# A change to a kernel

A Trainium2 kernel in raw Bass. Each change is traced through the code before it is run; then its result is given, and at the end why.

## The inputs

From the reference program:

~~~python
D_MODEL = 1024
BATCH = 1
SEQ = 1024
DEPTH = 1
DEC_BATCH = 8
DEC_SEQ = 4
PAST_LEN = 2048
PAGE_SIZE = 128
HEAD_DIM = 64
MIX_WIDTH = D_MODEL
DIFF_HEADS = MIX_WIDTH // (4 * HEAD_DIM)
DIFF_WIDTH = DIFF_HEADS * 2 * HEAD_DIM
DIL_WIDTH = MIX_WIDTH - DIFF_WIDTH
DIL_HEADS = DIL_WIDTH // HEAD_DIM
DIL_CONFIGS = ((128, 1), (512, 4), (2048, 16))
MAX_WINDOW = max(w for w, _ in DIL_CONFIGS)
PROJ_WIDTH = 3 * DIFF_WIDTH + 3 * DIL_WIDTH
ROPE_THETA = 10000.0
ATTN_SCALE = HEAD_DIM ** -0.5
Q_BLOCK = 128
N_KEYS = 128
N_EXPERTS = N_KEYS * N_KEYS
PEER_HEADS = 8
PEER_QDIM = 256
PEER_TOPK = 16
PEER_BLOCK = 128
NORM_EPS = 1e-6
SUBLN_EPS = 1e-5
NEG_INF = -1e30
kernel_name = "hymba_diffattn_dilated_peer_adaln_step"
_drawn_inputs = setup_inputs
def setup_inputs(seed: int = 0) -> dict:
    key = jax.random.key(seed)
    ks = jax.random.split(key, 24)
    f32 = jnp.float32
    n_pages = PAST_LEN // PAGE_SIZE
    n_used = DEC_BATCH * n_pages
    n_pool = n_used + max(1, n_used // 4)
    win_buf = min(MAX_WINDOW, PAST_LEN)
    def nrm(k, shape, s=1.0):
        return jax.random.normal(k, shape, f32) * s
    page_table = jax.random.permutation(ks[6], n_pool)[:n_used].reshape(DEC_BATCH, n_pages).astype(jnp.int32)
    return {
        "x_prompt": nrm(ks[0], (BATCH, SEQ, D_MODEL)),
        "x_sample": nrm(ks[1], (DEC_BATCH, DEC_SEQ, D_MODEL)),
        "cache_k_diff": nrm(ks[2], (DEPTH, n_pool, PAGE_SIZE, DIFF_HEADS, 2 * HEAD_DIM)),
        "cache_v_diff": nrm(ks[3], (DEPTH, n_pool, PAGE_SIZE, DIFF_HEADS, 2 * HEAD_DIM)),
        "state_k_win": nrm(ks[4], (DEPTH, DEC_BATCH, win_buf, DIL_HEADS, HEAD_DIM)),
        "state_v_win": nrm(ks[5], (DEPTH, DEC_BATCH, win_buf, DIL_HEADS, HEAD_DIM)),
        "page_table": page_table,
        "c_prompt": nrm(ks[7], (BATCH, D_MODEL)),
        "c_sample": nrm(ks[8], (DEC_BATCH, D_MODEL)),
        "ada_w": nrm(ks[9], (DEPTH, D_MODEL, 6 * D_MODEL), D_MODEL ** -0.5),
        "ada_b": nrm(ks[10], (DEPTH, 6 * D_MODEL), 0.01),
        "norm_attn_g": 1.0 + nrm(ks[11], (DEPTH, D_MODEL), 0.01),
        "norm_ffn_g": 1.0 + nrm(ks[12], (DEPTH, D_MODEL), 0.01),
        "w_in": nrm(ks[13], (DEPTH, D_MODEL, PROJ_WIDTH), D_MODEL ** -0.5),
        "w_o": nrm(ks[14], (DEPTH, MIX_WIDTH, D_MODEL), MIX_WIDTH ** -0.5),
        "diff_lambda": nrm(ks[15], (DEPTH, 4, HEAD_DIM), 0.1),
        "diff_subln_g": 1.0 + nrm(ks[16], (DEPTH, 2 * HEAD_DIM), 0.01),
        "peer_wq": nrm(ks[17], (DEPTH, D_MODEL, PEER_HEADS * PEER_QDIM), D_MODEL ** -0.5),
        "peer_keys": nrm(ks[18], (DEPTH, PEER_HEADS, 2, N_KEYS, PEER_QDIM // 2), (PEER_QDIM // 2) ** -0.5),
        "peer_u": nrm(ks[19], (DEPTH, N_EXPERTS, D_MODEL), D_MODEL ** -0.5),
        "peer_v": nrm(ks[20], (DEPTH, N_EXPERTS, D_MODEL), PEER_HEADS ** -0.5),
        "final_norm_g": 1.0 + nrm(ks[21], (D_MODEL,), 0.01),
    }
def setup_inputs(seed=0):
    import zlib
    import numpy as np
    out = dict(_drawn_inputs(seed))
    spreads = {}
    factors = {'ada_b': 3.217,
     'norm_attn_g': 6.442,
     'norm_ffn_g': 23.991,
     'diff_subln_g': 38.915,
     'final_norm_g': 29.862}
    for name, (base, spread) in spreads.items():
        noise = np.random.default_rng([zlib.crc32(name.encode()), seed]).standard_normal(out[name].shape)
        drawn = base * np.exp(spread * noise) if base else spread * noise
        out[name] = __import__('jax').numpy.asarray(drawn.astype(out[name].dtype))
    for name, factor in factors.items():
        out[name] = (out[name] * factor).astype(out[name].dtype)
    return out
~~~

## The kernel

This version passes the check below. Parts that the changes do not touch are left out, as marked.

~~~python
import math
from contextlib import ExitStack
import concourse.bass as bass
import numpy as np
from concourse import mybir
ACT = mybir.ActivationFunctionType
ALU = mybir.AluOpType
AX = mybir.AxisListType
F32 = mybir.dt.float32
F32R = mybir.dt.float32r
U32 = mybir.dt.uint32
I32 = mybir.dt.int32
ds = bass.ds
P = 128
D = 1024
KC = D // P
TP = 1024
NT = TP // P
NSEQ, SQ = 8, 4
TS = NSEQ * SQ
T = TP + TS
GROUP = 512
PROJ = 6 * GROUP
# ... lines 24 to 33 left out
NK = 128
PH = 8
TOPK = 16
NHC = 2 * PH
SHIFT1, SCALE1, GATE1, SHIFT2, SCALE2, GATE2 = range(6)
ND = 5
DT = ND * P
NBD, WD = 2, DT // 2
# ... lines 42 to 46 left out
        self.sem, self.base, self.n, self.per = nc.alloc_semaphore(name), 0, 0, 0
# ... lines 48 to 50 left out
        self.start, self.n, self.per = self.now(), 0, per
# ... lines 52 to 61 left out
def host_tables():
# ... lines 63 to 75 left out
    row, part = np.arange(P) % SQ, np.arange(P) // TS
# ... lines 77 to 93 left out
def project(nc, io, keep):
# ... lines 95 to 99 left out
    HALF = KC // 2
    PHASES = 3
    BLOCKS = NMOD // PHASES
# ... lines 103 to 106 left out
    with ExitStack() as ctx:
        def sb(name, shape, dt=F32):
            return ctx.enter_context(nc.sbuf_tensor(name, shape, dt))
# ... lines 110 to 191 left out
        with nc.Block() as block:
            @block.sync
            def _(sp):
# ... lines 195 to 214 left out
                def store(n):
# ... lines 216 to 221 left out
                    if i < NT:
                        sp.dma_start(io["s_proj"][i * P:(i + 1) * P, g * GROUP:(g + 1) * GROUP], src).then_inc(stored[u], 16)
# ... lines 224 to 226 left out
                    else:
                        sp.dma_start(io["s_proj"][TP:T, g * GROUP:(g + 1) * GROUP], src).then_inc(stored[u], 16)
# ... lines 229 to 255 left out
                sp.dma_start(rope[P - TS:P, NT], io["t_rope"][TP:T]).then_inc(rope_in, 16)
# ... lines 257 to 279 left out
            def _(act):
                def split_w(m):
# ... lines 282 to 286 left out
                    nc.scalar.activation(whi[:, gi % 2, half * HALF:(half + 1) * HALF],
                                         raw[:, n % RAW].rearrange("p (k n) -> p k n", k=HALF), ACT.Copy).then_inc(whi_done, 1)
                def row(phase):
                    act.wait_ge(ada_used, KC * (phase + 1))
                    if phase:
                        act.wait_ge(row_turned, phase)
                        act.wait_ge(late_lo, 1)
                    nc.scalar.activation(mrow[:], pM[:], ACT.Copy).then_inc(row_out, 1)
# ... lines 295 to 316 left out
                nc.scalar.activation(hi[:, :, TP:T], late, ACT.Copy).then_inc(late_hi, 1)
                for m in range(2, 4):
                    split_w(m)
                for n in range(UNITS):
# ... lines 321 to 325 left out
                    for phase in range(1, PHASES):
                        if n == ADA_AT[phase] + KC:
                            row(phase)
# ... lines 329 to 332 left out
            def _(pe):
# ... lines 334 to 351 left out
                def unit(n):
# ... lines 353 to 362 left out
                    cols = slice(i * P, (i + 1) * P) if i < NT else slice(T - P, T)
                    for k in range(KC):
# ... lines 365 to 368 left out
                        mm = split_product(nc, pj[:, n % BANKS], hi[:, k, cols], lo[:, k, cols], whi[:, gi % 2, k],
# ... lines 370 to 398 left out
            def _(v):
# ... lines 400 to 425 left out
                def late_columns():
# ... lines 427 to 430 left out
                    step(v, dve, nc.vector.tensor_tensor(seqs(late), seqs(xT[:, :, TP:T]), each(gs1[:, :, 1:NCOND]),
                                                         ALU.mult))
                    step(v, dve, nc.vector.tensor_tensor(late, late,
                                                         rstd[:, TP:T].unsqueeze(1).to_broadcast([P, KC, TS]), ALU.mult))
# ... lines 435 to 439 left out
                    nc.vector.tensor_tensor(lo[:, :, TP:T], late, hi[:, :, TP:T], ALU.subtract).then_inc(late_lo, 1)
# ... lines 441 to 478 left out
                nc.vector.tensor_scalar(rstd[:].rearrange("p (b w) -> p b w", b=NBK), pj[:, 0:NBK, 0:W], 1.0 / D, EPS,
# ... lines 480 to 500 left out
            def _(pool):
                def low_w(m):
# ... lines 503 to 505 left out
                    ks_of = slice(half * HALF, (half + 1) * HALF)
                    nc.gpsimd.tensor_tensor(wlo[:, gi % 2, ks_of], raw[:, n % RAW].rearrange("p (k n) -> p k n", k=HALF),
# ... lines 508 to 515 left out
def copy_window(eng, io, t, j):
# ... lines 517 to 519 left out
    return eng.dma_start(new[:, ds(j * n, n)], old[:, ds(j * n + SQ * GROUP, n)])
def load_pages(sp, io, keep, b):
    for p in range(PAGES):
        page = sp.value_load(keep.pages[0:1, b * PAGES + p:b * PAGES + p + 1], min_val=0,
                             max_val=io["kv_pages"].shape[0] - 1)
        sp.dma_start(keep.kv0[:, p], io["kv_pages"][ds(page, 1)].rearrange("a p n -> (a p) n")).then_inc(keep.kv0_in, 16)
def prompt_attn(nc, io, keep):
# ... lines 527 to 531 left out
    with ExitStack() as ctx:
        def sb(name, shape, dt=F32):
            return ctx.enter_context(nc.sbuf_tensor(name, shape, dt))
# ... lines 535 to 538 left out
        S = sb("a_S", [P, LEAD, 2, TP])
# ... lines 540 to 562 left out
        view = io["s_proj"][0:TP, :].rearrange("(i p) (g n) -> p i g n", p=P, g=6)
# ... lines 564 to 577 left out
        with nc.Block() as block:
            @block.sync
            def _(sp):
                sp.dma_start(bias[:], io["t_prompt_bias"]).then_inc(bias_in, 16)
                sp.dma_start(keep.pages[:], io["page_table"].rearrange("b g -> (b g)").unsqueeze(0)).then_inc(pages_in, 16)
                for j in range(CHUNKS):
                    g, c, u = j // CH, j % CH, j % 2
                    cols = slice(c * P, (c + 1) * P)
                    if j >= 2:
                        sp.wait_ge(turned, fill_qk[j - 2, 3] + 1)
                    for t in range(2):
                        sp.dma_start(qk[:, u, t], view[:, :, 3 * g + t, cols]).then_inc(qk_in[u], 16)
                    if j >= 2:
                        sp.wait_ge(mixed, NB * (j - 1))
                    sp.dma_start(vv[:, u], view[:, :, 3 * g + 2, cols]).then_inc(v_in[u], 16)
# ... lines 593 to 749 left out
W = T // NBK
# ... lines 751 to 753 left out
def sample_attn(nc, io, keep):
# ... lines 755 to 760 left out
    with ExitStack() as ctx:
        def sb(name, shape, dt=F32):
            return ctx.enter_context(nc.sbuf_tensor(name, shape, dt))
# ... lines 764 to 770 left out
        S = sb("s_S", [P, SW])
# ... lines 772 to 817 left out
        with nc.Block() as block:
            @block.sync
            def _(sp):
                sp.dma_start(new, io["s_proj"][TP:T, :]).then_inc(small_in, 16)
# ... lines 822 to 832 left out
            def _(pool):
                nc.gpsimd.memset(qd[:], 0.0).then_inc(zeroed, 1)
                for b in range(NSEQ):
                    for g in range(2):
                        if b or g:
                            pool.wait_ge(mixed, 2 * b + g)
                        pool.dma_start(vnew[:], io["s_proj"][TP + SQ * b:TP + SQ * (b + 1), (2 + 3 * g) * GROUP:
# ... lines 840 to 904 left out
            def _(v):
# ... lines 906 to 954 left out
                for c in range(CH):
                    first, last = ((2 * c + s) * SQ for s in range(2))
                    late = keep.OT[:, c, TP:T].rearrange("p (j b q) -> p j b q", j=4, b=2)
# ... lines 958 to 960 left out
                    for s in range(2):
                        rows = slice(HD * s, HD * s + HD)
                        at = (2 * c + s) * SQ
                        nc.vector.tensor_copy(keep.OT[rows, CH + c, TP:T].rearrange("p (j b q) -> p j b q", j=4, b=2),
# ... lines 965 to 980 left out
def mix_out(nc, io, keep):
    BLOCKS = (slice(DT, T), slice(0, WD), slice(WD, DT))
# ... lines 983 to 988 left out
    with ExitStack() as ctx:
        def sb(name, shape, dt=F32):
            return ctx.enter_context(nc.sbuf_tensor(name, shape, dt))
# ... lines 992 to 999 left out
        hr = sb("o_hr", [P, GP + 1, D])
        sub = sb("o_sub", [P, 1])
        room = hr[:].rearrange("p g d -> p (g d)")
        hsq = room[:, 0:2 * T].rearrange("p (u t) -> p u t", u=2)
        hrs = room[:, 2 * T:3 * T]
# ... lines 1005 to 1049 left out
        with nc.Block() as block:
            @block.sync
            def _(sp):
# ... lines 1053 to 1069 left out
                for b in range(NBL):
                    sp.wait_ge(added, KC * (b + 1))
                    for n in (0, CH):
                        sp.dma_start(io["s_x"][:, n:n + CH, BLOCKS[b]], keep.OT[:, place(n):place(n) + CH, BLOCKS[b]]
# ... lines 1074 to 1081 left out
            def _(act):
                def head_hi(j):
# ... lines 1084 to 1086 left out
                    nc.scalar.activation(keep.hi_g[:, c], keep.OT[:, c, DT:T], ACT.Copy)
                    nc.scalar.activation(keep.hi_d[:, c], keep.OT[:, c, 0:DT], ACT.Copy).then_inc(ohi_done, 1)
# ... lines 1089 to 1108 left out
                def rows_away(k):
                    act.wait_ge(h_turned, k + 1)
                    cols = slice(k * P, (k + 1) * P)
                    pt = pB[:, bank_of(k)].rearrange("p (g n) -> p g n", n=P)
                    nc.scalar.activation(hr[:, 0:GP, cols], pt[:, 0:GP], ACT.Copy)
                    nc.scalar.activation(hr[0:TS, GP, cols], pt[0:TS, GP], ACT.Copy).then_inc(h_rows, 1)
# ... lines 1115 to 1149 left out
            def _(pool):
                def head_lo(j):
                    c = HEADS[j]
                    pool.wait_ge(ohi_done, j + 1)
                    nc.gpsimd.tensor_tensor(keep.lo_g[:, c], keep.OT[:, c, DT:T], keep.hi_g[:, c], ALU.subtract)
                    nc.gpsimd.tensor_tensor(keep.lo_d[:, c], keep.OT[:, c, 0:DT], keep.hi_d[:, c], ALU.subtract
# ... lines 1156 to 1228 left out
            def _(v):
                def add(m):
                    b, n = m // KC, m % KC
                    gate = keep.mod[:, GATE1 * KC + n]
                    row = keep.OT[:, place(n)]
                    v.wait_ge(mixed, m + 1)
                    if b == 0:
# ... lines 1236 to 1238 left out
                        nc.vector.tensor_tensor(row[:, TP:T], row[:, TP:T], late[:, n], ALU.add)
                    cols = slice(BLOCKS[b].start, BLOCKS[b].start + own(b))
                    nc.vector.scalar_tensor_tensor(out=row[:, cols], in0=pj[:, m % BANKS, 0:own(b)], scalar=gate[:, 0:1],
                                                   in1=row[:, cols], op0=ALU.mult, op1=ALU.add).then_inc(added, 1)
                def scaled(b, k):
# ... lines 1244 to 1248 left out
                    cols = slice(BLOCKS[b].start, BLOCKS[b].start + own(b))
                    nc.vector.scalar_tensor_tensor(out=part[:, m % 2, 0:own(b)], in0=keep.OT[:, place(k), cols],
# ... lines 1251 to 1260 left out
                def late_columns():
# ... lines 1262 to 1265 left out
                    for n in (0, CH):
                        x = nc.vector.tensor_tensor(seqs(late[:, n:n + CH]), seqs(keep.OT[:, place(n):place(n) + CH, TP:T]),
# ... lines 1268 to 1291 left out
                for b in range(NBL):
                    v.wait_ge(summed, KC * (b + 1))
                    nc.vector.tensor_scalar(rstd[:, 0:width(b)], pB[:, b, 0:width(b)], 1.0 / D, EPS, ALU.mult, ALU.add
# ... lines 1295 to 1314 left out
def peer_route(nc, io, keep):
    HALF = P // 2
# ... lines 1317 to 1323 left out
    ORDER = list(range(ND)) + [NT] + list(range(ND, NT))
    PLACE = {i: n for n, i in enumerate(ORDER)}
    SPOTS, OPEN = 32, 25
    LATE = len(ORDER) - ND
    spread_at = -(-ND // LATE) * NGT
    EXPS = tuple(NHC + 3 + 3 * i for i in range(ND))
    TURNS = (NHC + 5, NHC + 9)
    def rows_before(spot):
        return ND * NGT * spot // (SPOTS * LATE)
    WIDE = (GTK, DT)
    PER_TILE = WIN_SHARES // (ND - 1)
    COPY_EVERY = -(-NGT // PER_TILE)
    assert PER_TILE * (ND - 1) == WIN_SHARES and -(-NGT // COPY_EVERY) == PER_TILE
    with ExitStack() as ctx:
        def sb(name, shape, dt=F32):
            return ctx.enter_context(nc.sbuf_tensor(name, shape, dt))
        room = keep.OT[:].rearrange("p k t -> p (k t)")
        s, rest = (room[:, n * NHC * NK:(n + 1) * NHC * NK].rearrange("p (c n) -> p c n", n=NK) for n in range(2))
        hot1, hot2 = (room[:, n * NHC * NK:(n + 1) * NHC * NK].rearrange("p (s t n) -> p s t n", s=SLOTS, t=GT)
                      for n in range(2, 4))
        top = room[:, 4 * NHC * NK:4 * NHC * NK + NHC * TOPK].rearrange("p (c k) -> p c k", c=NHC)
# ... lines 1345 to 1355 left out
        off = sb("r_off", [P, 2, 2, NK])
# ... lines 1357 to 1360 left out
        G = sb("r_G", [P, 2, NK, HALF])
        spare = G[:].rearrange("p h i t -> p (h i t)")
        wq = spare[:, 0:2 * D].rearrange("p (u k n) -> p u k n", u=2, k=KC)
        keysT = spare[:, 2 * D:2 * D + NHC * NK].rearrange("p (c n) -> p c n", c=NHC)
        at0 = 2 * D + NHC * NK
        qT = spare[:, at0:at0 + 2 * DT].rearrange("p (u t) -> p u t", u=2)
        S = spare[:, at0 + 2 * DT:at0 + 4 * DT].rearrange("p (u i n) -> p u i n", u=2, i=ND)
        left = spare[:, at0 + 4 * DT:at0 + 5 * DT].rearrange("p (i n) -> p i n", i=ND)
        kept = spare[:, NK * HALF:NK * HALF + 2 * ND * NHC * TOPK].rearrange("p (w i n) -> p w i n", w=2, i=ND)
        at1 = NK * HALF + 2 * ND * NHC * TOPK
        picks = spare[:, at1:at1 + ND * 3 * PH * TOPK].rearrange("p (i n k) -> p i n k", i=ND, n=3)
        tops, ats = (kept[:, w].rearrange("p i (c k) -> p i c k", c=NHC) for w in range(2))
        pp = ctx.enter_context(nc.psum_tensor("r_pp", [P, 512], F32))
        pG = ctx.enter_context(nc.psum_tensor("r_pG", [P, SLOTS, GT, NK], F32))
        pS = ctx.enter_context(nc.psum_tensor("q_pS", [P, 3, 4, NK], F32))
# ... lines 1376 to 1394 left out
        hot2_done = nc.alloc_semaphore("r_hot2_done")
        off_done = nc.alloc_semaphore("r_off_done")
        last_done = nc.alloc_semaphore("r_last_done")
        spread = nc.alloc_semaphore("r_spread")
        g_out = nc.alloc_semaphore("r_g_out")
        g_stored = keep.g_stored
# ... lines 1401 to 1407 stand in the diff
            return picks[:, i] if i < ND else pick_late[:]
        def turned_at(i):
            banks = [pp[:]] + [pS[:, n].rearrange("p t n -> p (t n)") for n in (2, 0, 1)]
            return banks[i % len(banks)]
        def width(i):
            return P if i < NT else TS
        with nc.Block() as block:
            @block.sync
            def _(sp):
                def weights(x):
                    sp.dma_start(wq[:, x % 2], io["wq_t"][x % NHC]).then_inc(wq_in[x % 2], 16)
                def load(n):
                    i = ORDER[ND + n]
                    if n:
                        sp.wait_ge(s_used, n)
                    sp.dma_start(s[0:width(i)], io["s_s"][i * P:i * P + width(i)]).then_inc(s_in, 16)
# ... lines 1424 to 1426 left out
                for x in range(2 * NHC):
# ... lines 1428 to 1431 left out
                    if x >= NHC:
                        sp.wait_ge(s_out, x + 1)
                        sp.dma_start(io["s_s"][DT:TP, c].rearrange("(i p) n -> p i n", p=P), S[:, x % 2, 0:GP]
                                     ).then_inc(s_stored[x % 2], 16)
                        sp.dma_start(io["s_s"][TP:T, c], S[0:TS, x % 2, GP]).then_inc(s_stored[x % 2], 16)
                for u in range(2):
                    sp.wait_ge(s_stored[u], stores(2 * NHC - 2 + u))
# ... lines 1439 to 1445 stand in the diff
                        load(i + 1)
                    store(i)
            @block.vector
            def _(v):
                def rows(i, g):
                    pickT = pickTs[:, i % 2]
# ... lines 1452 to 1459 left out
                def firsts(x):
                    v.wait_ge(s_out, x + 1)
                    for lo in (0, BEST):
                        for i in range(ND):
                            y = nc.vector.max(tops[:, i, x, lo:lo + BEST], (left if lo else S[:, x % 2])[:, i])
                        step(v, dve, y)
                        for i in range(ND):
# ... lines 1467 to 1475 left out
                def search(i, between):
                    w, n = width(i), PLACE[i] - ND
                    v.wait_ge(s_in, 16 * n + 16)
                    for lo in (0, BEST):
                        src = s if lo == 0 else rest
# ... lines 1481 to 1485 left out
                        for c in range(NHC):
                            x = nc.vector.max_index(at[0:w, c, lo:lo + BEST], top[0:w, c, lo:lo + BEST], src[0:w, c])
                            if lo == 0:
                                x = nc.vector.match_replace(rest[0:w, c], top[0:w, c, 0:BEST], s[0:w, c], -3e38)
# ... lines 1490 to 1497 left out
                def join(i, top, at, atf, between):
# ... lines 1499 to 1510 left out
                    other = rest.rearrange("p c n -> p (c n)").rearrange("p (h n) -> p h n", h=PH)
# ... lines 1512 to 1564 left out
                def gather_list(i):
                    w, t = width(i), i - ND
# ... lines 1567 to 1569 left out
                    x = nc.vector.scalar_tensor_tensor(out=idx, in0=pick[0:w, 0], scalar=float(NK), in1=pick[0:w, 1],
# ... lines 1571 to 1595 left out
                for i in range(ND):
# ... lines 1597 to 1606 left out
                for i in ORDER[ND:]:
                    search(i, between)
                    gather_list(i)
                assert spots[0] == SPOTS * LATE and made[0] == ND * NGT
            @block.scalar
            def _(act):
# ... lines 1613 to 1625 left out
                def queries_away(x):
# ... lines 1627 to 1629 left out
                    if x < NHC:
                        nc.scalar.activation(qT[:, x % 2].rearrange("p (b w) -> p b w", b=NBD), pq[:, x % 2, :, 0:WD],
# ... lines 1632 to 1662 left out
                def leave(i, g):
                    h, at = g // GROUPS, GT * (g % GROUPS)
                    act.wait_ge(spread, NGT * i + g + 1)
                    if i:
                        act.wait_ge(g_stored[h], 16 * i)
                    elif g == GROUPS:
                        act.wait_ge(pick_turned, ND)
                    nc.scalar.activation(G[:, h, :, at:at + GT], pG[:, g % SLOTS].rearrange("p t i -> p i t"),
# ... lines 1671 to 1673 left out
                for i in range(ND):
                    for g in range(NGT):
                        for n in range(LATE):
                            if NGT * i + g == rows_before(SPOTS * n + OPEN):
                                exps(ORDER[ND + n])
                        leave(i, g)
                        ahead = NGT * i + g + SLOTS
                        if ahead < ND * NGT:
                            make(ahead // NGT, ahead % NGT)
                        if i < ND - 1 and g % COPY_EVERY == 0:
                            copy_window(act, io, "k", PER_TILE * i + g // COPY_EVERY).then_inc(keep.win_out, 16)
                    if NGT * (i + 1) == spread_at:
                        act.wait_ge(sample_done, 2)
                        for n in range(P // TS):
                            cols = slice(n * TS, (n + 1) * TS)
                            act.dma_start(keep.g_w[cols, GP * P:STEPS], keep.s_w[:, cols]).then_inc(keep.spread_out, 16)
            @block.gpsimd
            def _(pool):
# ... lines 1692 to 1699 left out
                for i in range(ND):
# ... lines 1701 to 1717 left out
                    if NGT * (i + 1) == spread_at:
                        pool.wait_ge(sample_done, 1)
                        for n in range(P // TS):
                            cols = slice(n * TS, (n + 1) * TS)
                            pool.dma_start(keep.g_idx[cols, GP * P:STEPS], keep.s_idx[:, cols]).then_inc(keep.idx_out, 16)
            @block.tensor
            def _(pe):
                def queries(x):
# ... lines 1726 to 1733 left out
                    else:
                        for b in range(NBD):
                            cols = slice(b * WD, (b + 1) * WD)
                            for k in range(KC):
                                mm = split_product(nc, pq[:, u, b, 0:WD], wh[:, u, k], wl[:, u, k], keep.hi_d[:, k, cols],
                                                   keep.lo_d[:, k, cols], k == 0, k == KC - 1)
                    mm.then_inc(queried, 1)
                def scores(x):
# ... lines 1742 to 1747 left out
                    for i in range(ND if x < NHC else GP + 1):
# ... lines 1749 to 1765 left out
                for i in range(ND):
                    for g in range(NGT):
# ... lines 1768 to 1781 left out
                        if i == 0 and g == 2 * SLOTS:
                            pe.wait_ge(pick_out, 1)
                            turn(ND - 1)
CQ = 4
NQ = NK // CQ
DOTS = CQ * NBD
OUTS = NBD * KC
RING = 4
SUMS = 2
def peer_experts(nc, io, keep):
    with ExitStack() as ctx:
        def sb(name, shape, dt=F32):
            return ctx.enter_context(nc.sbuf_tensor(name, shape, dt))
        uu = sb("e_u", [P, 2, KC, P])
        vv = sb("e_v", [P, 2, D])
        uh = sb("e_uh", [P, 2, KC, P], F32R)
        ul = sb("e_ul", [P, 2, KC, P], F32R)
        act_out = sb("e_act", [P, 2, WD])
        dots = sb("e_dots", [P, RING])
        gel = sb("e_gel", [P, RING])
        wts = sb("e_wts", [P, RING])
        vh = sb("e_vh", [P, CQ, D], F32R)
        vl = sb("e_vl", [P, CQ, D], F32R)
# ... lines 1805 to 1813 stand in the diff
        pY = ctx.enter_context(nc.psum_tensor("e_pY", [P, D], F32))
        h = ctx.enter_context(nc.psum_tensor("e_h", [P, D], F32))
        u_in = [nc.alloc_semaphore(f"e_u_in{u}") for u in range(2)]
        v_in = [nc.alloc_semaphore(f"e_v_in{u}") for u in range(2)]
        g_in = [nc.alloc_semaphore(f"e_g_in{u}") for u in range(2)]
        uv_in = [nc.alloc_semaphore(f"e_uv_in{u}") for u in range(RING)]
        h_in = nc.alloc_semaphore("e_h_in")
# ... lines 1821 to 1826 left out
        p_done = nc.alloc_semaphore("e_p_done")
# ... lines 1828 to 1840 left out
        vview = io["peer_uv"].rearrange("(c e) d -> c e d", e=NK)[:, :, D:2 * D]
        V_AT = (0, 2, 4, 5)
        NR = 2 * STEPS // NQ
        assert NR * NQ == 2 * STEPS
        BESIDE = (2, 2, 2, 1, 2, 1, 1, 0) + (0,) + (1,) * (OUTS - 1)
        assert len(BESIDE) == DOTS + OUTS and sum(BESIDE) == NR
        def share(slot):
            return range(sum(BESIDE[:slot]), sum(BESIDE[:slot + 1]))
        def dots_of(j):
# ... lines 1850 to 1855 stand in the diff
            return min(s // P, GP)
        def first_of(s):
            return s % P == 0 and s // P <= GP
        def last_of(s):
            return s == STEPS - 1 or (s % P == P - 1 and s // P < GP)
        with nc.Block() as block:
            @block.sync
            def _(sp):
                for u in range(2):
                    sp.dma_start(vv[:, u], vview[u]).then_inc(v_in[u], 16)
# ... lines 1866 to 1889 stand in the diff
                pe.sem_inc(added, SUMS)
                def dot(i, c):
                    pe.wait_ge(uh_done, CQ * i + c + 1)
                    for b in range(NBD):
                        m = NBD * c + b
                        pe.wait_ge(p_done, DOTS * i + m + 1)
                        cols = slice(b * WD, (b + 1) * WD)
                        for k in range(KC):
                            nc.tensor.matmul(pa[:, m % 2, 0:WD], uh[:, c % 2, k], keep.hi_d[:, k, cols], start=(k == 0), stop=False)
                            nc.tensor.matmul(pa[:, m % 2, 0:WD], uh[:, c % 2, k], keep.lo_d[:, k, cols], start=False, stop=False)
                        if b == 0:
                            pe.wait_ge(ul_done, CQ * i + c + 1)
                        for k in range(KC):
                            x = nc.tensor.matmul(pa[:, m % 2, 0:WD], ul[:, c % 2, k], keep.hi_d[:, k, cols], start=False,
                                                 stop=(k == KC - 1))
                        x.then_inc(dotted, 1)
                def out(i):
                    pe.wait_ge(vh_done, CQ * i + CQ)
                    for b in range(NBD):
                        cols = slice(b * WD, (b + 1) * WD)
                        pe.wait_ge(ph_done, DOTS * i + NBD * (CQ - 2) + b + 1)
                        for k in range(KC):
# ... lines 1912 to 1914 left out
                            for c in range(CQ):
                                if k == 0 and c == CQ - 1:
                                    pe.wait_ge(ph_done, DOTS * i + NBD * (CQ - 1) + b + 1)
                                nc.tensor.matmul(po[:, n % SUMS, 0:WD], vh[:, c, rows], ph[:, c, cols], start=(c == 0), stop=False)
                            if n == 0:
                                pe.wait_ge(vl_done, CQ * i + CQ)
                            for c in range(CQ):
                                nc.tensor.matmul(po[:, n % SUMS, 0:WD], vl[:, c, rows], ph[:, c, cols], start=False, stop=False)
                            if k == 0:
                                pe.wait_ge(pl_done, DOTS * i + NBD * (CQ - 1) + b + 1)
                            for c in range(CQ):
                                x = nc.tensor.matmul(po[:, n % SUMS, 0:WD], vh[:, c, rows], pl[:, c, cols], start=False,
                                                     stop=(c == CQ - 1))
                            x.then_inc(summed, 1)
                with pe.Fori(0, NQ) as i:
                    for c in range(CQ):
# ... lines 1931 to 1933 left out
            def _(act):
                def split_u(c):
                    act.wait_ge(u_in[c % 2], 16 * (c // 2) + 16)
                    if c >= 2:
                        act.wait_ge(dotted, NBD * (c - 2) + NBD)
                    nc.scalar.activation(uh[:, c % 2], uu[:, c % 2], ACT.Copy).then_inc(uh_done, 1)
                def split_v(c):
                    act.wait_ge(v_in[c % 2], 16 * (c // 2) + 16)
                    if c >= CQ:
                        act.wait_ge(summed, OUTS * (c // CQ))
                    nc.scalar.activation(vh[:, c % CQ], vv[:, c % 2], ACT.Copy).then_inc(vh_done, 1)
                def gelus(i, m):
                    n = DOTS * i + m
                    c, b = m // NBD, m % NBD
                    act.wait_ge(dotted, n + 1)
                    nc.scalar.activation(pa[:, m % 2, 0:WD], pa[:, m % 2, 0:WD], ACT.Gelu).then_inc(gelu_done, 1)
                    if b == 1 and c < 2:
                        split_u(CQ * i + 2 + c)
                    act.wait_ge(p_done, n + 3)
                    if i:
                        act.wait_ge(summed, OUTS * i)
                    nc.scalar.activation(ph[:, c, b * WD:(b + 1) * WD], act_out[:, m % 2], ACT.Copy).then_inc(ph_done, 1)
                def h_load(t):
                    act.dma_start(hrow, io["s_h"][t]).then_inc(h_in, 16)
                def h_copy(t):
                    act.wait_ge(h_in, 16 * t + 16)
                    nc.scalar.activation(h[:], hrow, ACT.Copy).then_inc(h_ready, 1)
                    if t < GP:
                        act.wait_ge(h_ready, t + 1)
                        h_load(t + 1)
# ... lines 1964 to 1969 left out
                def gathers(i, slot):
                    for j in share(slot):
# ... lines 1972 to 1977 left out
                        if s is not None and last_of(s):
                            t = tile_of(s)
                            act.wait_ge(row_added, s + 1)
                            if t:
                                act.wait_ge(grow_out, 16 * t)
                            nc.scalar.activation(grow, pY[:], ACT.Copy).then_inc(grow_done, 1)
                            act.wait_ge(grow_done, t + 1)
# ... lines 1985 to 1993 stand in the diff
                        gelus(i, m)
                        if m in V_AT:
                            split_v(CQ * i + V_AT.index(m))
                        gathers(i, m)
                    for n in range(OUTS):
                        if n in (0, 2) and i + 1 < NQ:
                            split_u(CQ * (i + 1) + n // 2)
# ... lines 2001 to 2003 left out
            def _(v):
                def row_dot(s):
# ... lines 2006 to 2011 left out
                    nc.vector.tensor_tensor_reduce(uv[:, r, 0:D], uv[:, r, 0:D], h[:], 1.0, 0.0, ALU.mult, ALU.add,
                                                   dots[:, r:r + 1]).then_inc(row_dotted, 1)
                def row_sum(s):
                    r = s % RING
                    v.wait_ge(row_weighed, s + 1)
                    if first_of(s):
                        if s:
                            v.wait_ge(grow_done, tile_of(s))
                        x = nc.vector.tensor_scalar(pY[:], uv[:, r, D:2 * D], wts[:, r:r + 1], None, ALU.mult)
                    else:
                        v.wait_ge(row_added, s)
                        x = nc.vector.scalar_tensor_tensor(out=pY[:], in0=uv[:, r, D:2 * D], scalar=wts[:, r:r + 1],
# ... lines 2024 to 2030 left out
                        s = sums_of(NR * i + j)
                        if s is not None:
                            row_sum(s)
                def weigh(i, m):
                    n = DOTS * i + m
# ... lines 2036 to 2044 stand in the diff
                    gathers(i, ops[1:])
                def add(i, n):
                    b, k = n // KC, n % KC
                    cols = slice(b * WD, (b + 1) * WD)
                    v.wait_ge(summed, OUTS * i + n + 1)
                    if i:
                        v.wait_ge(added, OUTS * (i - 1) + n + 1 + SUMS)
                        x = nc.vector.tensor_tensor(acc[:, k, cols], po[:, n % SUMS, 0:WD], acc[:, k, cols], ALU.add)
                    else:
                        x = nc.vector.tensor_copy(acc[:, k, cols], po[:, n % SUMS, 0:WD])
                    x.then_inc(added, 1)
                for i in range(NQ):
# ... lines 2057 to 2062 left out
            def _(pool):
# ... lines 2064 to 2066 left out
                def low_v(c):
                    pool.wait_ge(vh_done, c + 1)
                    nc.gpsimd.tensor_tensor(vl[:, c % CQ], vv[:, c % 2], vh[:, c % CQ], ALU.subtract).then_inc(vl_done, 1)
# ... lines 2070 to 2082 left out
                for n in range(2):
                    pool.wait_ge(keep.g_stored[n], 16 * ND)
# ... lines 2085 to 2088 left out
                for i in range(NQ):
                    for m in range(DOTS):
                        if m % NBD == 1 and m // NBD < 2:
                            low_u(CQ * i + 2 + m // NBD)
                        if m in V_AT:
                            low_v(CQ * i + V_AT.index(m))
                        gathers(i, m)
                    for n in range(OUTS):
                        if n in (0, 2) and i + 1 < NQ:
                            low_u(CQ * (i + 1) + n // 2)
                        gathers(i, DOTS + n)
def finish(nc, io, keep):
    with ExitStack() as ctx:
        def sb(name, shape, dt=F32):
            return ctx.enter_context(nc.sbuf_tensor(name, shape, dt))
        xT = sb("f_xT", [P, KC, T])
        sq = sb("f_sq", [P, 2, T])
        rstd = sb("f_rstd", [P, T])
        y = sb("f_y", [P, 2, D])
        small = sb("f_small", [P, KC, TS])
        rows = sb("f_rows", [P, GP + 1, D])
# ... lines 2110 to 2129 left out
        with nc.Block() as block:
            @block.sync
            def _(sp):
                sp.dma_start(rows[:], io["s_go"].rearrange("g p d -> p g d")).then_inc(rows_in, 16)
                sp.dma_start(gsel[:], io["t_gsel"]).then_inc(rows_in, 16)
                sp.dma_start(xT[:], io["s_x"]).then_inc(x_in, 16)
# ... lines 2136 to 2143 left out
            def _(v):
                v.wait_ge(x_in, 16)
                for k in range(KC):
                    gate = keep.mod[:, GATE2 * KC + k]
                    nc.vector.scalar_tensor_tensor(out=xT[:, k, 0:DT], in0=keep.acc[:, k], scalar=gate[:, 0:1],
                                                   in1=xT[:, k, 0:DT], op0=ALU.mult, op1=ALU.add)
# ... lines 2150 to 2152 left out
                    nc.vector.tensor_tensor(xT[:, k, TP:T], xT[:, k, TP:T], small[:, k], ALU.add)
                    nc.vector.scalar_tensor_tensor(out=xT[:, k, DT:TP], in0=pg[:, k % 2, 0:GP * P], scalar=gate[:, 0:1],
                                                   in1=xT[:, k, DT:TP], op0=ALU.mult, op1=ALU.add).then_inc(added, 1)
                v.wait_ge(summed, KC)
                nc.vector.tensor_scalar(rstd[:].rearrange("p (b w) -> p b w", b=NBK), ps[:, :, 0:W], 1.0 / D, EPS,
# ... lines 2158 to 2165 left out
                for i in range(NT + 1):
# ... lines 2167 to 2170 left out
                    nc.vector.tensor_copy(y[0:w, i % 2, 512:D], pt[0:w, 1]).then_inc(y_out[1], 1)
# ... lines 2172 to 2187 left out
            def _(pe):
                pe.wait_ge(rows_in, 32)
                def turn_rows(k):
                    if k >= 2:
                        pe.wait_ge(added, k - 1)
                    cols = slice(k * P, (k + 1) * P)
                    for g in range(GP):
                        nc.tensor.transpose(pg[:, k % 2, g * P:(g + 1) * P], rows[:, g, cols], keep.ident[:])
                    nc.tensor.matmul(pg[:, k % 2, GP * P:GTK], rows[:, GP, cols], gsel[:], start=True, stop=True
# ... lines 2197 to 2231 left out
    before = nc.snapshot_sems()
# ... lines 2233 to 2235 left out
def build(nc, io):
    keep = Keep()
    with ExitStack() as ctx:
        def sb(name, shape, dt=F32):
            return ctx.enter_context(nc.sbuf_tensor(name, shape, dt))
        keep.ident = sb("k_ident", [P, P])
        keep.ones = sb("k_ones", [P, P])
        keep.iota = sb("k_iota", [P, NK])
        keep.param = sb("k_param", [P, NMOD + 3 * KC + 1])
        keep.mod = sb("k_mod", [P, NMOD, NCOND])
        keep.gs2 = sb("k_gs2", [P, KC, NCOND])
        keep.neglam = sb("k_neglam", [P, 1])
        keep.halves = sb("k_halves", [P, 2])
        keep.sign = sb("k_sign", [P, 2])
        keep.OT = sb("k_OT", [P, KC, T])
        keep.kv0_in = nc.alloc_semaphore("k_kv0_in")
# ... lines 2252 to 2257 left out
        keep.acc = room[:, 0:KC * DT].rearrange("p (k t) -> p k t", k=KC)
        keep.rest = room[:, KC * DT:KC * T]
        keep.hi_d = sb("k_hi_d", [P, KC, DT], F32R)
        keep.lo_d = sb("k_lo_d", [P, KC, DT], F32R)
        keep.g_idx = sb("k_g_idx", [P, STEPS], I32)
        keep.g_w = sb("k_g_w", [P, STEPS])
        keep.s_idx = sb("k_s_idx", [TS, PH * TOPK], I32)
        keep.s_w = sb("k_s_w", [TS, PH * TOPK])
        keep.g_stored = [nc.alloc_semaphore(f"k_g_stored{n}") for n in range(2)]
        keep.spread_out = nc.alloc_semaphore("k_spread_out")
        keep.idx_out = nc.alloc_semaphore("k_idx_out")
        keep.win_out = nc.alloc_semaphore("k_win_out")
# ... lines 2270 to 2276 left out
        nc.clear_and_free_semaphores(keep.g_stored + [keep.spread_out, keep.idx_out, keep.win_out, keep.kv0_in])
INPUTS = ["x_prompt", "x_sample", "state_k_win", "state_v_win", "page_table",
          "c_prompt", "c_sample", "ada_w", "ada_b", "norm_attn_g", "norm_ffn_g", "w_in", "diff_lambda",
          "diff_subln_g", "final_norm_g"]
OUTPUTS = {
    "y_prompt": (1, TP, D), "y_sample": (NSEQ, SQ, D),
    "k_diff_prompt": (1, 1, TP, 4, 128), "v_diff_prompt": (1, 1, TP, 4, 128),
    "k_win_prompt": (1, 1, TP, 8, 64), "v_win_prompt": (1, 1, TP, 8, 64),
# ... lines 2285 to 2291 stand in the diff
    from concourse.bass_utils import run_bass_kernel_spmd
    nc = bacc.Bacc("TRN2", target_bir_lowering=False, num_devices=1)
    arrays = {name: np.ascontiguousarray(inputs[name]) for name in INPUTS} | host_tables()
    x = np.concatenate([np.asarray(inputs["x_prompt"])[0], np.asarray(inputs["x_sample"]).reshape(TS, D)])
    arrays["wo_t"] = np.ascontiguousarray(np.asarray(inputs["w_o"])[0].reshape(KC, P, KC, P).transpose(2, 1, 0, 3))
    arrays["x_t"] = np.ascontiguousarray(x.T.reshape(KC, P, T).swapaxes(0, 1))
    wq, keys = np.asarray(inputs["peer_wq"])[0], np.asarray(inputs["peer_keys"])[0]
    arrays["wq_t"] = np.ascontiguousarray(wq.reshape(KC, P, NHC, P).transpose(2, 1, 0, 3))
    arrays["keys_t"] = np.ascontiguousarray(keys.reshape(NHC, NK, P).transpose(2, 0, 1))
    arrays["kv_pages"], arrays["kv_state"] = key_value_tables(inputs)
    u, v = inputs["peer_u"][0], inputs["peer_v"][0]
    arrays["peer_ut"] = np.ascontiguousarray(np.asarray(u).reshape(NK, NK, KC, P).transpose(0, 3, 2, 1))
    arrays["peer_uv"] = np.concatenate([np.asarray(u), np.asarray(v)], axis=1)
    io = {name: nc.dram_tensor(name, a.shape, mybir.dt.from_np(a.dtype), kind="ExternalInput").ap()
          for name, a in arrays.items()}
    for name, shape in OUTPUTS.items():
        io[name] = nc.dram_tensor(name, shape, F32, kind="ExternalOutput").ap()
    for name, shape in SCRATCH.items():
        io[name] = nc.dram_tensor(name, shape, F32).ap()
# ... lines 2311 to 2313 left out
~~~

## The check

Each version is built for the chip and then run in the instruction-level simulator with its race detector on. The run must end, and the outputs must be finite and agree with the reference within bounds. A version can fail by a data race, a semaphore race, a deadlock, NaN or inf, wrong values, a read of memory that it has not written, or a refusal by the build. The simulator fills memory that was never written with NaN and refuses most reads of bytes that still belong to an earlier tile. The race detector takes semaphore waits and drains, with what follows from them, as order. Queue order serves between TensorE's matmuls and transposes, except in the row-tile case below; on another engine it does not order a compute instruction's write after an earlier compute instruction's read, whatever the distance. It also counts as data races, when nothing orders them, two engines on one PSUM bank and 32-partition quadrant, reads included; two matmuls from different row tiles of one tiling mode into one bank and quadrant; and two Pool instructions in which different Q7 cores both read or both write the same 16 partitions, the cores being counted from each operand's start partition. A wait on an engine's compute instruction covers its earlier compute instructions. Most reads of SBUF or PSUM bytes last written under another tensor's name are refused, padding included.

## Change 1, to the kernel above

~~~diff
--- before.py
+++ after.py
@@ -1401,7 +1401,7 @@
         sample_done = nc.alloc_semaphore("r_sample_done")
         second_done = nc.alloc_semaphore("r_second_done")
         dve = Steps(nc, "r_dve")
-        gview = io["s_g"].rearrange("i j t -> j i t")
+        gview = io["s_g"].rearrange("n j i t -> n j (i t)")
         def stores(x):
             return 32 * ((x - NHC) // 2 + 1)
         def pick_of(i):
@@ -1439,7 +1439,7 @@
                 def store(i):
                     for h in range(2):
                         sp.wait_ge(g_out, NGT * i + GROUPS * (h + 1))
-                        sp.dma_start(gview[:, :, i * P + HALF * h:i * P + HALF * (h + 1)], G[:, h]).then_inc(g_stored[h], 16)
+                        sp.dma_start(gview[2 * i + h], G[:, h].rearrange("p i t -> p (i t)")).then_inc(g_stored[h], 16)
                 load(0)
                 for i in range(ND):
                     if i + 1 < LATE:
@@ -1805,9 +1805,10 @@
         ph = sb("e_ph", [P, CQ, DT], F32R)
         pl = sb("e_pl", [P, CQ, DT], F32R)
         uv = sb("e_uv", [P, RING, 2 * D])
-        G = keep.rest[:, 0:2 * DT].rearrange("p (u t) -> p u t", u=2)
-        hrow = keep.rest[:, 2 * DT:2 * DT + D]
-        grow = keep.rest[:, 2 * DT + D:2 * DT + 2 * D]
+        G = keep.rest[:, 0:4 * DT].rearrange("p (u h n) -> p u h n", u=2, h=2 * ND)
+        Gt = G.rearrange("p u h (c t) -> p u h c t", c=2)
+        hrow = sb("e_hrow", [P, D])[:]
+        grow = sb("e_grow", [P, D])[:]
         acc = keep.acc
         pa = ctx.enter_context(nc.psum_tensor("e_pa", [P, 2, 512], F32))
         po = ctx.enter_context(nc.psum_tensor("e_po", [P, SUMS, 512], F32))
@@ -1850,6 +1851,7 @@
             return None if j and j % 2 == 0 else (j + 1) // 2 if j + 1 < 2 * STEPS else None
         def sums_of(j):
             return (j // 2 - 1 if j and j % 2 == 0 else STEPS - 1 if j == 2 * STEPS - 1 else None)
+        gview = io["s_g"].rearrange("n j (q c) t -> q j n (c t)", c=2)
         def row(view, c):
             return view[ds(c, 1)].rearrange("a e d -> (a e) d")
         def tile_of(s):
@@ -1866,24 +1868,25 @@
                 for n in range(2):
                     sp.wait_ge(keep.g_stored[n], 16 * ND)
                 for u in range(2):
-                    sp.dma_start(G[:, u], io["s_g"][u]).then_inc(g_in[u], 16)
+                    sp.dma_start(G[:, u], gview[u]).then_inc(g_in[u], 16)
                 def load_u(i, c):
                     sp.wait_ge(ul_done, CQ * i + c - 1)
                     sp.dma_start(uu[:, c % 2], uview[ds(CQ * i + c, 1)].rearrange("a p k e -> (a p) k e")).then_inc(u_in[c % 2], 16)
                 def load_g(i, c):
-                    sp.wait_ge(p_done, NBD * (CQ * i + c - 1) + 2)
-                    sp.dma_start(G[:, c % 2], row(io["s_g"], CQ * i + c)).then_inc(g_in[c % 2], 16)
+                    sp.wait_ge(p_done, NBD * (CQ * i + c - 2) + 2)
+                    q = c % CQ // 2
+                    sp.dma_start(G[:, q], gview[ds(2 * i + c // 2, 1)].rearrange("a p n t -> (a p) n t")).then_inc(g_in[q], 16)
                 def load_v(i, c):
                     sp.wait_ge(vl_done, CQ * i + c - 1)
                     sp.dma_start(vv[:, c % 2], row(vview, CQ * i + c)).then_inc(v_in[c % 2], 16)
                 for c in (2, 3):
                     load_u(0, c)
                 with sp.Fori(0, NQ - 1) as i:
-                    for load, c in ((load_v, 2), (load_g, 2), (load_u, 4), (load_v, 3), (load_g, 3), (load_u, 5), (load_g, 4),
-                                    (load_v, 4), (load_v, 5), (load_g, 5), (load_u, 6), (load_u, 7)):
+                    for load, c in ((load_v, 2), (load_u, 4), (load_v, 3), (load_g, 4), (load_u, 5), (load_v, 4), (load_v, 5),
+                                    (load_g, 6), (load_u, 6), (load_u, 7)):
                         load(i, c)
-                for load, c in ((load_v, 2), (load_g, 2), (load_v, 3), (load_g, 3)):
-                    load(NQ - 1, c)
+                for c in (2, 3):
+                    load_v(NQ - 1, c)
             @block.tensor
             def _(pe):
                 pe.sem_inc(p_done, 2)
@@ -1985,9 +1988,11 @@
                             act.dma_start(io["s_go"][t], grow).then_inc(grow_out, 16)
                 act.dma_start(uu[:, 0], uview[0]).then_inc(u_in[0], 16)
                 act.dma_start(uu[:, 1], uview[1]).then_inc(u_in[1], 16)
-                h_load(0)
                 split_u(0)
                 split_u(1)
+                for n in range(2):
+                    act.wait_ge(keep.g_stored[n], 16 * ND)
+                h_load(0)
                 h_copy(0)
                 for i in range(NQ):
                     for m in range(DOTS):
@@ -2036,9 +2041,11 @@
                     c, b = m // NBD, m % NBD
                     cols = slice(b * WD, (b + 1) * WD)
                     ops = share(m)
-                    v.wait_ge(g_in[c % 2], 16 * ((CQ * i + c) // 2) + 16)
+                    v.wait_ge(g_in[c // 2], 16 * i + 16)
                     v.wait_ge(gelu_done, n + 1)
-                    nc.vector.tensor_tensor(act_out[:, m % 2], pa[:, m % 2, 0:WD], G[:, c % 2, cols], ALU.mult).then_inc(p_done, 1)
+                    nc.vector.tensor_tensor(act_out[:, m % 2].rearrange("p (h t) -> p h t", h=ND),
+                                            pa[:, m % 2, 0:WD].rearrange("p (h t) -> p h t", h=ND),
+                                            Gt[:, c // 2, ND * b:ND * (b + 1), c % 2], ALU.mult).then_inc(p_done, 1)
                     gathers(i, ops[:1])
                     v.wait_ge(ph_done, n + 1)
                     nc.vector.tensor_tensor(pl[:, c, cols], act_out[:, m % 2], ph[:, c, cols], ALU.subtract).then_inc(pl_done, 1)
@@ -2285,7 +2292,7 @@
     "k_diff_sample": (1, NSEQ, SQ, 4, 128), "v_diff_sample": (1, NSEQ, SQ, 4, 128),
     "k_win_sample": (1, NSEQ, PAST, 8, 64), "v_win_sample": (1, NSEQ, PAST, 8, 64),
 }
-SCRATCH = {"s_proj": (T, PROJ), "s_x": (P, KC, T), "s_s": (T, NHC, NK), "s_g": (NK, NK, DT),
+SCRATCH = {"s_proj": (T, PROJ), "s_x": (P, KC, T), "s_s": (T, NHC, NK), "s_g": (2 * ND, NK, NK, P // 2),
            "s_h": (GP + 1, P, D), "s_go": (GP + 1, P, D)}
 def kernel(**inputs):
     import concourse.bacc as bacc
~~~

### Trace

1. The hunks in order.
   - Route `gview`: DRAM `s_g` becomes (n, j, i·t).
   - Route `store`: writes block `gview[2 * i + h]` from `G[:, h]`, incrementing `g_stored[h]`.
   - Experts: `G` takes 4·DT floats of `keep.rest`, with view `Gt`. `hrow` and `grow` become SBUF tensors of D floats.
   - Experts `gview`: chunk pairs.
   - SP: preload, `load_g` wait and slot, loop list, tail.
   - ACT: `h_load(0)` moves after the splits and behind new `g_stored` waits.
   - DVE `weigh`: new `g_in` index and wait value, 3-D operands.
   - `SCRATCH`: `s_g` becomes (10, 128, 128, 64).

2. Store shape. With ND = 5, n = 2i+h runs 0..9. `gview[n]` is [128, 8192], each row contiguous. `G[:, h]` is [128, 128, 64], also contiguous, flattened to 8192. Element (p, i', t) lands in `s_g[n, p, i', t]`, where n is the token half-tile (token // 64). All ten blocks are written once: i=0 gives 0 and 1, i=2 gives 4 and 5, i=4 gives 8 and 9. The `g_out` waits are unchanged. A row is 32 KiB, and 128 partitions give few descriptors, far under the 65,535 per engine.

3. Load shape. `"n j (q c) t -> q j n (c t)"` gives [64, 128, 10, 128], and (c t) merges because c steps 64 elements over t's 64. `G[:, u]` is [128, 10, 128], as 2·10·128 = 2560 = 4·DT. `keep.rest` holds 8·(1056−640) = 3328 floats, so 2560 fits. The old layout used 1280+2048 = 3328, the same bytes or more. Runs are 512 bytes, 1280 per load.

4. Is the dynamic load legal? `gview[ds(2 * i + c // 2, 1)].rearrange("a p n t -> (a p) n t")` merges a size-1 dim of step 128 with p of step 8192. Unlike `row(vview, ...)`, whose outer step is 128 inner steps, the two are not contiguous. With a of size 1 the merged pattern is still exactly [8192, 128], so it is well defined; whether the builder's merge accepts it cannot be read here. This stays a residual doubt.

5. Does the product take the right elements? For b=0 columns 0..319 are half-tiles 0..4, and for b=1 they are 5..9: `Gt[:, c // 2, ND*b:ND*(b+1), c % 2]` is [128, 5, 64]. The views of `act_out` and `pa` split 320 as 5·64. Chunk 4i+c is pair 2i+c//2, member c%2: c=0 and 1 read slot 0, c=2 and 3 slot 1. The operation has one PSUM input and one SBUF input, all starting at partition 0, with fp32 SBUF output, which is legal on VectorE.

6. Slot reuse. `pe.sem_inc(p_done, 2)` offsets `p_done`. `load_g(i, 4)` waits 2·(4i+2)+2: at i=0 that is 6, four products (m=0..3), so chunks 0 and 1 are consumed before slot 0 is rewritten with pair 2. `load_g(0, 6)` waits 10, eight products, before slot 1 takes pair 3. At i=15 the waits are 126 and 130. At i=30 the pairs are 62 and 63, the last of 64, for iteration 31; so the tail needs no G load.

7. Semaphore counts. `g_in[q]` rises by 16 at preload and 16 per Fori trip; DVE waits 16·i+16, giving 16, 32, ..., 512, and 32 increments arrive. Could two loads on one `g_in[q]` be in flight together? The later waits for products that themselves waited for the earlier load's full count, so no wait can be met by mixed engine increments.

8. Can the new SP order block? Trip i waits in turn: `vl_done` 4i+1 (made at m=0), `ul_done` 4i+3 (m=1), `vl_done` 4i+2 (m=2), product m=3, `ul_done` 4i+4 (m=3), `vl_done` 4i+3 (m=4), 4i+4 (m=5), product m=7, then `ul_done` 4i+5 and 4i+6 in the out part. V chunk 2, needed at m=4, is issued first; V chunk 3, needed at m=5, is issued before `load_g(i, 4)`, which needs only m=3. `load_u(i, 4)` precedes it on a wait met at m=1. Each wait is met by work whose loads precede it. No cycle appears.

9. Memory released by the router. Route stores from `r_G` may still be in flight when the experts begin, which is why SP and Pool wait `g_stored` at 80. `hrow` is now stack memory and may overlap `r_G`. ACT waits `g_stored[n] >= 16 * ND` for both before `h_load(0)`, and everything later on ACT follows. `grow` is written later still on ACT. The earlier `uu`, `vv`, `uh` writes keep their allocation positions. `split_u` moving before `h_load` needs only `u_in`. The `g_stored` increments come from stores already queued, so the ACT wait ends.

10. New names. `hrow` is written by DMA under `e_hrow`, then read after `h_in`; the next load waits `h_ready`. `grow` is written by ACT after `grow_out`, and its DMA waits `grow_done`. `G` is still written and read under `k_OT`.

11. Space: growth is 8192 bytes, so a sum is due, taking small tensors as 32-byte padded. Persistent: 1536 (ident, ones, iota) + 320 + 1728 + 288 + 96 + 33792 + 40960 + 3328 (`g_idx`, `g_w`, STEPS 416) + 1024 = 83072. STEPS agrees with `NR`: 832/32 = 26, the sum of BESIDE. Experts: 32768 (`uu`, `vv`, `uh`, `ul`) + 2560 + 96 + 32768 (`vh`, `vl`) + 20480 (`ph`, `pl`) + 32768 (`uv`) = 121440. Total 204512 + 8192 = 212704. The Trainium skill's SBUF page gives about 208 KiB usable, roughly 212,800 bytes, leaving about 100. `pages` and `hi_g` are allocated on left-out lines; a further 512-byte persistent tensor would overflow. The printed tensors fit, narrowly.

12. Weighing. Indices, counts, order and values agree throughout. What remains is the narrow space total and the size-1 merge, both refusals if they fail. The riskiest new access is the DMA into `hrow` over memory the router's stores may still read, closed by `act.wait_ge(keep.g_stored[n], 16 * ND)` before `h_load(0)`. The forecast is a pass, with a build refusal as the likeliest alternative.

Verdict before the run: it passes the check (chance of passing: 80 in 100).

### Result

The version passed the check. It also gave the right result on a Trainium2 chip.

## Why change 1 passed

A near version failed with a data race:

~~~text
RaceCondition: Single-core race (core 0)
WRITE(e_hrow) without proper synchronization with prior op READ(r_G) that updates k_g_stored1 to 80, but this WRITE only waited on k_g_stored1 >= 64 since its last clear or decrement (49 increments before that are not counted). Both are SDMA packets (numbered per (queue, engine) ring, over the whole run, in the order their producers registered them): prior is packets on HWDGE queue of SP (qSPDynamicHW) engines 0,1,2,3,4,5,6,7,8,9,10,11,12,13,14,15 (#441 on engine 0); current is packets on HWDGE queue of Activation (qActDynamicHW) engines 0,1,2,3,4,5,6,7,8,9,10,11,12,13,14,15 (#34 on engine 0): [cut]
[cut]
~~~

From that version to this one:

~~~diff
--- before.py
+++ after.py
@@ -1989,7 +1989,9 @@
                 act.dma_start(uu[:, 0], uview[0]).then_inc(u_in[0], 16)
                 act.dma_start(uu[:, 1], uview[1]).then_inc(u_in[1], 16)
-                h_load(0)
                 split_u(0)
                 split_u(1)
+                for n in range(2):
+                    act.wait_ge(keep.g_stored[n], 16 * ND)
+                h_load(0)
                 h_copy(0)
                 for i in range(NQ):
~~~

The fragile place is `hrow`. It was a slice of `keep.rest`; it is now `sb("e_hrow", [P, D])`, a stack tensor on bytes that the router's `r_G` held. SP's last stores, `sp.dma_start(gview[2 * i + h], G[:, h]...)`, may still be reading `r_G` when the experts begin.

In the near version `h_load(0)` preceded `split_u(0)`. The printed ACT waits on `g_stored` are those in `leave`, `act.wait_ge(g_stored[h], 16 * i)`, at most 64 with i = 4. The fifth store of each half brings the semaphore to 80. The message says this: WRITE(e_hrow) against READ(r_G), which updates `k_g_stored1` to 80, while the write waited only for 64.

The passing version puts `act.wait_ge(keep.g_stored[n], 16 * ND)` for both halves, 80 each, before `h_load(0)`. The rule comes from the message and the DMA skill page: only the full completion count shows that a DMA has finished, and queues of different issuers are not ordered.

In the original kernel `hrow` lay in `keep.rest`, outside `r_G`, so the load needed no such wait. The new `s_g` layout agrees between store, load and product. The rewrite of `G` is held by `NBD * (CQ * i + c - 2) + 2`: 6 and 10 in the first trip.

The trace in hindsight. The forecast was right. Step 9 decided it: `hrow` may overlap `r_G`, and the two ACT waits at 80 precede `h_load(0)`; the near run confirms that overlap. Recounted and agreeing: 1280 runs per load, pairs 62 and 63 at i = 30, 512 on each `g_in`, and 204512 + 8192 = 212704 bytes for the printed tensors.

The pass settles step 4's doubt about the size-1 merge and step 11's doubt about space: the build accepted both. Step 11's narrow margin rested on left-out allocations, so it was not proof. Step 9's remark on `uu`, `vv` and `uh` leaned on their unchanged positions without proving where they lie.

To carry over. When a buffer moves from a kept region to a newly allocated tensor, check which earlier tensor's bytes it may take. When those DMAs are on another engine's queue, the engine issuing its first write must be ordered after the completion of every DMA still reading them, here the count of 80 and not the 64 it had already seen.
